# A change to a kernel

A Trainium2 kernel in Tile. Each change is traced through the code before it is run; then its result is given, and at the end why.

## The inputs

From the reference program:

~~~python
D_MODEL = 1024
BATCH = 1
SEQ = 1024
DEPTH = 1
N_HEADS = 8
HEAD_DIM = 64
ATT_WIDTH = N_HEADS * HEAD_DIM
PATTERNS = ((128, 1), (512, 4), (2048, 16))
SSM_GROUPS = 16
SSM_GROUP_CH = 16
SSM_WIDTH = SSM_GROUPS * SSM_GROUP_CH
SSM_STATE = 64
D_FF = 2048
CONV_W = 3
IN_WIDTH = 3 * ATT_WIDTH + SSM_WIDTH + 2 * D_MODEL
EPS = 1e-6
NEG_INF = -1e30
kernel_name = "gated_dilated_attn_s5_hybrid_block"
_drawn_inputs = setup_inputs
def setup_inputs(seed: int = 0) -> dict:
    key = jax.random.key(seed)
    ks = jax.random.split(key, 32)
    f32 = jnp.float32
    L, D, G, N, C = DEPTH, D_MODEL, SSM_GROUPS, SSM_STATE, SSM_GROUP_CH
    nrm = lambda k, shape, sc: jax.random.normal(k, shape, f32) * sc
    inp = {}
    inp["x"] = nrm(ks[0], (BATCH, SEQ, D), 1.0)
    inp["c"] = nrm(ks[1], (BATCH, D), 1.0)
    inp["w_ada"] = nrm(ks[2], (L, D, 6 * D), 0.5 * D ** -0.5)
    inp["b_ada"] = nrm(ks[3], (L, 6 * D), 0.02)
    inp["g_mix"] = 1.0 + nrm(ks[4], (L, D), 0.02)
    inp["w_in"] = nrm(ks[5], (L, D, IN_WIDTH), D ** -0.5)
    inp["b_gate"] = nrm(ks[6], (L, 2 * D), 0.02)
    inp["a_re"] = -0.5 + nrm(ks[7], (L, G, N), 0.01)
    inp["a_im"] = jnp.pi * jnp.arange(N, dtype=f32)[None, None, :] + nrm(ks[8], (L, G, N), 0.01)
    inp["log_dt"] = jax.random.uniform(ks[9], (L, G), f32, math.log(1e-3), math.log(1e-1))
    inp["b_re"] = nrm(ks[10], (L, G, N, C), (2 * C) ** -0.5)
    inp["b_im"] = nrm(ks[11], (L, G, N, C), (2 * C) ** -0.5)
    inp["c_re"] = nrm(ks[12], (L, G, C, N), (2 * N) ** -0.5)
    inp["c_im"] = nrm(ks[13], (L, G, C, N), (2 * N) ** -0.5)
    inp["d_skip"] = nrm(ks[14], (L, SSM_WIDTH), 1.0)
    inp["w_glu"] = nrm(ks[15], (L, SSM_WIDTH, SSM_WIDTH), SSM_WIDTH ** -0.5)
    inp["b_glu"] = nrm(ks[16], (L, SSM_WIDTH), 0.02)
    inp["w_proj_att"] = nrm(ks[17], (L, ATT_WIDTH, D), ATT_WIDTH ** -0.5)
    inp["w_proj_ssm"] = nrm(ks[18], (L, SSM_WIDTH, D), SSM_WIDTH ** -0.5)
    inp["w_out"] = nrm(ks[19], (L, D, D), D ** -0.5)
    inp["g_ffn"] = 1.0 + nrm(ks[20], (L, D), 0.02)
    inp["w_up"] = nrm(ks[21], (L, D, 2 * D_FF), D ** -0.5)
    inp["w_conv"] = nrm(ks[22], (L, CONV_W, D_FF), CONV_W ** -0.5)
    inp["b_conv"] = nrm(ks[23], (L, D_FF), 0.02)
    inp["w_down"] = nrm(ks[24], (L, D_FF, D), D_FF ** -0.5)
    inp["g_final"] = 1.0 + nrm(ks[25], (D,), 0.02)
    return inp
def setup_inputs(seed=0):
    import zlib
    import numpy as np
    out = dict(_drawn_inputs(seed))
    spreads = {}
    factors = {'b_ada': 3.139,
     'g_mix': 8.0,
     'b_gate': 8.0,
     'a_re': 64.0,
     'a_im': 64.0,
     'log_dt': 64.0,
     'b_re': 64.0,
     'b_im': 64.0,
     'c_re': 64.0,
     'c_im': 64.0,
     'b_glu': 30.879,
     'g_ffn': 8.0,
     'b_conv': 23.106,
     'g_final': 7.808}
    for name, (base, spread) in spreads.items():
        noise = np.random.default_rng([zlib.crc32(name.encode()), seed]).standard_normal(out[name].shape)
        drawn = base * np.exp(spread * noise) if base else spread * noise
        out[name] = __import__('jax').numpy.asarray(drawn.astype(out[name].dtype))
    for name, factor in factors.items():
        out[name] = (out[name] * factor).astype(out[name].dtype)
    return out
~~~

## The kernel

This version passes the check below. Parts that the changes do not touch are left out, as marked.

~~~python
import math
from contextlib import ExitStack
import numpy as np
import concourse.bass as bass
import concourse.tile as tile
from concourse import mybir
from concourse.masks import make_identity
F32 = mybir.dt.float32
R32 = mybir.dt.float32r
AF = mybir.ActivationFunctionType
OP = mybir.AluOpType
PSUM = bass.MemoryType.PSUM
P = 128
D = 1024
S = 1024
KT = D // P
HF = 512
NH = 8
HD = 64
G = 16
NS = 64
C = 16
T = 8
J = S // T
DFF = 2048
FT = DFF // P
EPS = 1e-6
BIG = 1e30
WARM = 26
DOTS = ((5, 3), (5, 6), (6, 1), (6, 3), (7, 2), (7, 2), (7, 3), (7, 5))
POOL_DOTS = (4,)
STATS = ((7, 0),)
A2PACE, A2AHEAD, A2DELAY = 8.0, 2, 0.0
LEAD, FILL_PACE, SCORE_PACE = 9, 1.55, 1.2
SLOW_PACE, LAST_PACE, SLOW_END = 1.52, 0.5, 60
S5_LAG, S5_Y = 2.0, 2.0
C_BADA, C_GMIX, C_GFFN, C_GFIN, C_BGATE, C_BGLU, C_BCONV, C_WCONV = 0, 48, 56, 64, 72, 88, 90, 106
NCOL = 154
TWO_PI = 2.0 * math.pi
PI_1 = 6.28125
PI_2 = float(np.float32(np.round((TWO_PI - PI_1) * 2 ** 20) / 2 ** 20))
PI_3 = TWO_PI - PI_1 - PI_2
MAGIC = 1.5 * 2.0 ** 23
PI_IN = 3.1415925
class Weights:
    def __init__(self, b, items):
# ... lines 47 to 56 stand in the diff
                break
            self.held[second] = self.nl
            if second:
                t = b.raw2.tile([P, 1024], F32, name="wraw2", tag="wraw2")
            else:
                t = b.raw.tile([P, 1024], F32, name="wraw", tag="wraw")
            b.nc.sync.dma_start(t[:, :cols], ap)
            self.raw[self.nl] = t
            self.nl += 1
    def _split_to(self, n):
        b, nc = self.b, self.b.nc
        while self.ns < min(n, len(self.items)):
            self.finish()
            self._load_to(self.ns + 1)
            cols = self.items[self.ns][1]
            raw = self.raw.pop(self.ns)
            if self.ns >= self.small and ((self.ns - self.small) % 3 == 0 or self.wide + 2 <= self.ns < self.wide + 4 or
                                          self.ns >= len(self.items) - 2):
                w = b.A([P, 2, 1024], R32, "whA")
            else:
                w = b.whl.tile([P, 2, 1024], R32, name="whl", tag="whl")
            self.done[self.ns] = w
            lo = nc.vector if self.small + 1 < self.ns < self.small + KT + 1 else nc.gpsimd
            self.ns += 1
            self.pending = self._parts(w, raw, cols, lo, 256 if self.slow else cols, self.ns)
            if self.slow:
                b.spawn(self.pending)
            else:
                self.finish()
    def _parts(self, w, raw, cols, lo, step, n):
        nc = self.b.nc
        for c in range(0, cols, step):
            cs = slice(c, c + step)
            nc.scalar.activation(w[:, 0, cs], raw[:, cs], AF.Copy)
            lo.tensor_sub(w[:, 1, cs], raw[:, cs], w[:, 0, cs].bitcast(F32))
            if c + step == cols:
                self._load_to(n + 2)
            yield 0.8
    def finish(self):
        if self.pending is not None:
            self.b.drain(self.pending)
            for _ in self.pending:
                pass
            self.pending = None
    def get(self, i):
        self._split_to(i + 1)
        if self.ns == i + 1:
            self.finish()
        return self.done.pop(i)
    def prefetch(self, n):
        self._split_to(n)
class Builder:
    def __init__(self, tc, I, O):
        self.tc, self.nc, self.I, self.O = tc, tc.nc, I, O
        self.clock = 0.0
        self.bg = []
    def unit(self, us):
        self.clock += us
        for t in list(self.bg):
            while t in self.bg and t[1] <= self.clock:
                try:
                    t[1] = self.clock + next(t[0])
                except StopIteration:
                    self.bg.remove(t)
    def spawn(self, gen, delay=0.0):
        self.bg.append([gen, self.clock + delay])
    def drain(self, *gens):
        for t in list(self.bg):
            if not gens or t[0] in gens:
                for _ in t[0]:
                    pass
                self.bg.remove(t)
        if self.bg and not gens:
            self.drain()
    def ps(self, tag):
        return self.psum.tile([P, HF], F32, name="ps_" + tag, tag=tag, bufs={"mm": 2, "s": 2, "t": 2, "o": 2}[tag])
    def A(self, shape, dt, name="pgA"):
        return self.pgA.tile(shape, dt, name=name, tag="A")
    def B(self, shape, dt, name="pgB"):
        return self.pgB.tile(shape, dt, name=name, tag="B")
    def tp(self, dt=F32, shape=None):
        return self.tpp.tile(shape or [P, HF], dt, name="tp", tag="tp")
    def mm3(self, ps, wh, wl, xh, xl, first, last):
        nc = self.nc
        nc.tensor.matmul(ps, wh, xh, start=first, stop=False)
        nc.tensor.matmul(ps, wh, xl, start=False, stop=False)
        nc.tensor.matmul(ps, wl, xh, start=False, stop=last)
    def group(self, ps, w, kt, X, hf, c0=0):
        for k in range(kt):
            xh, xl = X(k, hf)
# ... lines 147 to 152 stand in the diff
def body(tc, I, O, dbg=None):
    b = Builder(tc, I, O)
    nc = tc.nc
    with ExitStack() as ctx:
        ctx.enter_context(tc.manual_schedule())
        cst = ctx.enter_context(tc.tile_pool(name="cst", bufs=1))
        b.whl = ctx.enter_context(tc.tile_pool(name="whl", bufs=2))
        b.pgA = ctx.enter_context(tc.tile_pool(name="pgA", bufs=17))
        b.pgB = ctx.enter_context(tc.tile_pool(name="pgB", bufs=6))
        b.raw = ctx.enter_context(tc.tile_pool(name="raw", bufs=1))
        b.psum = ctx.enter_context(tc.tile_pool(name="psum", bufs=1, space=PSUM))
        b.dram = ctx.enter_context(tc.tile_pool(name="dram", bufs=1, space=bass.MemoryType.DRAM))
        cpage = b.A([P, 2, D], F32, "cpage")
        load_c(b, cpage[:, 0])
        cols = cst.tile([P, NCOL], F32, name="cols")
        nc.sync.dma_start(cols, I["cols"])
        b.cols = cols
        p1 = ExitStack()
        pg1 = p1.enter_context(tc.tile_pool(name="pg1", bufs=1))
        b.tpp = p1.enter_context(tc.tile_pool(name="tp1", bufs=3))
        xs = [b.B([P, S], F32, "xk") if k < 6 else pg1.tile([P, S], F32, name=f"x{k}") for k in range(KT)]
        spar = cst.tile([P, 3, G], F32, name="spar")
        items = []
        for p in range(1, 4):
            items += [(I["wq"][p], 1024), (I["wk"][p], 1024)]
        items += [(I["wus"][1], 1024)]
        i_att = len(items) + 5
        att_order = "g0 g1 g2 p0 p1 p2 g3 p3 g4 p4 g5 p5 g6 p6 g7 p7".split()
        for it in att_order:
            m = int(it[1])
            items += [(I["wga"][m], 1024) if it[0] == "g" else (I["wpa"][m], 512)]
        i_mrg = len(items)
        merge_order = "g0 g1 g2 glu g3 g4 p0 g5 p2 g6 p4 g7 p6".split()
        for it in merge_order:
            items += [(I["wglu"], 512) if it == "glu" else (I["wgs"][int(it[1])], 1024) if it[0] == "g" else
                      (I["wps"][int(it[1]) // 2], 512)]
# ... lines 189 to 202 stand in the diff
        b.nones = cst.tile([P, P], F32, name="nones")
        nc.vector.memset(b.nones, -1.0)
        b.epsc = cst.tile([P, 1], F32, name="epsc")
        nc.vector.memset(b.epsc, EPS)
        mod = cst.tile([P, 48], F32, name="mod")
        gs1 = cst.tile([P, KT], F32, name="gs1")
        gs2 = cst.tile([P, KT], F32, name="gs2")
        mcol = cst.tile([P, 16, 4], F32, name="mcol")
        csil = cpage[:, 1]
        nc.scalar.activation(csil, cpage[:, 0], AF.Silu)
        wps = b.ps("o")
        for _ in range(WARM):
            nc.tensor.matmul(wps[:, :P], b.nones, b.nones, start=True, stop=True)
        halves = [slice(0, HF), slice(HF, S)]
        rr = pg1.tile([P, S], F32, name="rr")
        rows, raws = {}, {}
        def load_row(j):
            if j % 2 == 0:
                page = b.A([P, 2, D], F32, "ada")
                rows[j], rows[j + 1] = page[:, 0], page[:, 1]
            nc.sync.dma_start(rows[j], I["wada"][j * P:(j + 1) * P])
        def load_w(i):
            t = b.raw.tile([P, 1024], F32, name="wraw", tag="wraw") if i % 2 else \
                pg1.tile([P, 1024], F32, name="wvx", tag="wvx")
            src = I["w0"][i] if i < 4 else I["wv"][i - 4]
            for cs in halves if i == 0 else [slice(0, 1024)]:
                nc.sync.dma_start(t[:, cs], src[:, cs])
            raws[i] = t
        def split_w(i):
            raw = raws.pop(i)
            w = b.whl.tile([P, 2, 1024], R32, name="whl", tag="whl") if i in (0, 1, 5) else b.A([P, 2, 1024], R32, "whA")
            for cs in halves if i == 0 else [slice(0, 1024)]:
                nc.scalar.activation(w[:, 0, cs], raw[:, cs], AF.Copy)
                nc.gpsimd.tensor_sub(w[:, 1, cs], raw[:, cs], w[:, 0, cs].bitcast(F32))
                if i == 0:
                    xg_hi(0, [halves[1]] if cs.start == 0 else [])
            return w
        def xg_hi(k, parts):
            if k not in xg:
                xg[k] = b.A([P, 2, S], R32, "xg")
            for hs in parts:
                nc.scalar.activation(xg[k][:, 0, hs], xs[k][:, hs], AF.Copy, scale=gs1[:, k:k + 1])
        def row_dot(j):
            row = rows.pop(j)
            if j in POOL_DOTS:
                nc.gpsimd.tensor_mul(row, row, csil)
                nc.scalar.activation(row, row, AF.Copy, accum_out=mod[:, j:j + 1])
            else:
                ada_dot(nc, mod, j, row, csil)
            if j >= KT:
                nc.vector.tensor_add(mod[:, j:j + 1], mod[:, j:j + 1], cols[:, j:j + 1])
        def load_x(k):
            load_row(KT + k)
            nc.sync.dma_start(xs[k], I["xT"][k])
# ... lines 257 to 260 left out
        nc.sync.dma_start(spar, I["spar"])
        sqp = b.A([P, 2, S], F32, "sq")
        b0 = {k: b.ps(tag) for k, tag in zip(((1, 0), (2, 0), (0, 0), (3, 0), (1, 1), (2, 1), (0, 1)),
                                             ("s", "s", "t", "t", "mm", "mm", "o"))}
        w0, xg = [], {}
        def prep_a(k):
            row_dot(KT + k)
            nc.vector.tensor_scalar(gs1[:, k:k + 1], mod[:, KT + k:KT + k + 1], 1.0, cols[:, C_GMIX + k:C_GMIX + k + 1],
                                    op0=OP.add, op1=OP.mult)
            if k == 0:
                xg_hi(0, halves[:1])
# ... lines 272 to 289 left out
        late = {}
        for fn, at in ((row_dot, DOTS), (stats, STATS)):
# ... lines 292 to 323 left out
        for e in range(2):
            page = b.A([P, 4, HF], F32, "t0")
# ... lines 326 to 379 left out
        def put_v(t):
            if not V:
                V.extend(b.A([P, 8, 2, P], R32, "V") for _ in range(4))
            src = vps[t].rearrange("p (h d) -> p h d", h=8)
# ... lines 384 to 422 left out
        for hf in range(2):
# ... lines 424 to 464 left out
                vps += [b.ps(t) for t in ("mm", "mm", "o", "o")]
# ... lines 466 to 491 left out
                    ps = b.ps("mm")
# ... lines 493 to 498 left out
            ps = b.ps("mm")
# ... lines 500 to 524 left out
                        ps = b.ps("mm")
# ... lines 526 to 532 left out
        W.slow = True
        attention(b, V, QK, Oat, pS, near, far, ident, mcol, fill)
        W.finish()
        W.slow = False
# ... lines 537 to 542 left out
        b.raw2 = ctx.enter_context(tc.tile_pool(name="raw2", bufs=1))
# ... lines 544 to 564 left out
        def gate_ssm(m, wg):
            if m % 2 == 0:
                page = b.A([P, 2, S], F32, "sg")
                sgs[m], sgs[m + 1] = page[:, 0], page[:, 1]
            sig = sgs[m]
            for hf in range(2):
                ps = b.ps("mm")
                b.run(b.group(ps, wg, KT, U, hf))
                nc.scalar.activation(sig[:, hf * HF:(hf + 1) * HF], ps, AF.Sigmoid,
                                     bias=cols[:, C_BGATE + KT + m:C_BGATE + KT + m + 1])
# ... lines 575 to 595 left out
        def gen_ada():
            order = list(range(16, 24)) + list(range(32, 40))
# ... lines 598 to 606 left out
        def add_bias(j0, j1):
            nc.vector.tensor_add(mod[:, j0:j1], mod[:, j0:j1], cols[:, C_BADA + j0:C_BADA + j1])
        def gen_ada2(j0, pace, ahead):
            page = b.A([P, 2, D], F32, "cpage")
            load_c(b, page[:, 0])
            ld = []
            def load():
                ld.append(b.A([P, 2, D], F32, "ada2"))
                wa = I["wada"]
                nc.sync.dma_start(ld[-1], bass.AP(tensor=wa.tensor, offset=wa.offset + (j0 + 2 * len(ld) - 2) * P * D,
                                                  ap=[[D, P], [P * D, 2], [1, D]]))
            for n in range(ahead):
                yield pace / 2
                load()
            yield 6.0
            c2 = silu_of(b, page)
            for n in range(4):
                if len(ld) < min(4, n + 1 + ahead):
                    load()
                for q in range(2):
                    yield pace / 2
                    ada_dot(nc, mod, j0 + 2 * n + q, ld[n][:, q], c2)
            add_bias(j0, j0 + 8)
        for n, it in enumerate(merge_order):
            w = W.get(iw + n)
            if it == "glu":
                b.drain()
                W.prefetch(iw + n + 2)
                s5.glu(w)
                cs = b.B([P, 2, HF], F32, "cs")
                csl = cs.rearrange("p a b -> p (a b)")
                load_c(b, csl)
                for hf in range(2):
                    t = b.tp()
                    nc.scalar.activation(t, cs[:, hf], AF.Sigmoid)
                    nc.vector.tensor_mul(cs[:, hf], cs[:, hf], t)
                b.spawn(gen_ada())
            elif it[0] == "g":
                W.prefetch(iw + n + 2)
                gate_ssm(int(it[1]), w)
            else:
# ... lines 648 to 651 left out
                W.prefetch(iw + n + 2)
                for m in range(2):
                    proj_ssm(int(it[1]) + m, w, m * 256)
                    if n == len(merge_order) - 1:
                        W.prefetch(iw + n + 3)
        b.drain()
        for fn in lows:
            fn()
        add_bias(16, 24)
        add_bias(32, 40)
        nc.vector.scalar_tensor_tensor(gs2, mod[:, 32:40], 1.0, cols[:, C_GFFN:C_GFFN + KT], op0=OP.add, op1=OP.mult)
        p3.close()
        zs.clear()
        u.clear()
        Tm.clear()
        if dbg == "merged":
            for m in range(KT):
                for q in range(2):
                    nc.sync.dma_start(O["dbg"][m, q], merged[m][:, q].bitcast(F32))
            nc.sync.dma_start(O["mod"], mod)
            return
        p5 = ctx.enter_context(tc.tile_pool(name="p5", bufs=3))
# ... lines 674 to 680 stand in the diff
        ga2 = gen_ada2(24, A2PACE, A2AHEAD)
        b.spawn(ga2, A2DELAY)
        def residual(ps, m, hs, gate):
            nc.vector.scalar_tensor_tensor(h[m][:, hs], ps, mod[:, gate + m:gate + m + 1], h[m][:, hs],
                                           op0=OP.mult, op1=OP.add)
            if m == 0:
                nc.scalar.activation(acc[:, hs], h[m][:, hs], AF.Square)
            elif m < KT - 1:
                sq = b.tp()
                nc.scalar.activation(sq, h[m][:, hs], AF.Square)
                nc.gpsimd.tensor_add(acc[:, hs], sq, acc[:, hs])
# ... lines 692 to 711 stand in the diff
                w = W.get(i)
                W.prefetch(i + 3)
                if hf == 0 and m + 2 < KT:
                    load_h(m + 2)
                ps = b.ps("mm" if m % 2 else "s")
# ... lines 717 to 788 stand in the diff
                    for k in range(FT):
                        i = i_dn + hf * 2 * KT + 2 * m + k // 8
                        if k % 8 == 0 and i not in ws:
                            if not tail:
                                ws.clear()
                            ws[i] = W.get(i)
                            W.prefetch(i + 3)
                        w = ws[i]
                        if hf == 0 and m == 0 and k + 3 < FT:
                            split_f(0, k + 3)
                        if hf == 0 and m == KT - 1 and k >= 2:
                            split_f(1, k - 2)
                        d = fs[hf, k // 2][:, k % 2]
                        kk = (k % 8) * P
                        b.mm3(ps, w[:, 0, kk:kk + P], w[:, 1, kk:kk + P], d[:, 0, c0:c1], d[:, 1, c0:c1], k == 0, k == FT - 1)
                        b.unit(0.65 / len(pieces))
                    if hf == 0 and m == KT - 1:
                        split_f(1, FT - 2)
                        split_f(1, FT - 1)
                    residual(ps, m, hs, 40)
                    if m == KT - 1:
                        b.spawn(final(b, h, acc, last[hs.start], hs, cols, O), 1.5 if tail else 5.0)
                del ws, w
                if m < KT - 1:
                    hs = halves[hf]
                    nc.scalar.activation(h[m][:, hs], h[m][:, hs], AF.Copy, scale=cols[:, C_GFIN + m:C_GFIN + m + 1])
        b.drain()
def final(b, h, acc, last, hs, cols, O):
    nc = b.nc
    rms_of(b, acc[:, hs], last)
    yield 0.5
    for m0 in (6, 0, 2, 4):
        out = b.A([P, 2, 256], F32, "out") if hs.start else None
        for m in (m0 + 1, m0):
            o = out[:, m - m0] if hs.start else h[m][:, hs]
            if m == KT - 1:
                nc.vector.scalar_tensor_tensor(o, h[m][:, hs], cols[:, C_GFIN + m:C_GFIN + m + 1], acc[:, hs],
                                               op0=OP.mult, op1=OP.mult)
            else:
                (nc.gpsimd if m in (0, 2, 6) else nc.vector).tensor_mul(o, h[m][:, hs], acc[:, hs])
# ... lines 829 to 834 left out
def rms_of(b, acc, last):
    ps = b.ps("o")[:, :acc.shape[-1]]
    b.nc.tensor.matmul(ps, b.nones, acc, start=True, stop=False)
    b.nc.tensor.matmul(ps, b.nones, last, start=False, stop=True)
    list(rsqrt_of(b, acc, ps))
def rsqrt_of(b, r, ps):
    nc = b.nc
    nc.scalar.activation(r, ps, AF.Abs_reciprocal_sqrt, bias=b.epsc, scale=-1.0 / D)
    t = b.tp()[:, :r.shape[-1]]
    nc.scalar.activation(t, r, AF.Square, scale=math.sqrt(0.5 / D))
    yield
    nc.vector.scalar_tensor_tensor(t, ps, -EPS * D, t, op0=OP.add, op1=OP.mult)
    nc.vector.scalar_tensor_tensor(r, t, 1.5, r, op0=OP.add, op1=OP.mult)
def mod_a(nc, hi, x, t, gs, r, sh):
    nc.vector.scalar_tensor_tensor(t, x, gs, r, op0=OP.mult, op1=OP.mult)
    nc.scalar.activation(hi, t, AF.Identity, bias=sh)
def mod_b(nc, hi, lo, t, sh):
    nc.vector.scalar_tensor_tensor(lo, t, sh, hi.bitcast(F32), op0=OP.add, op1=OP.subtract)
def load_c(b, t):
    c = b.I["c"]
    b.nc.sync.dma_start(t, bass.AP(tensor=c.tensor, offset=c.offset, ap=[[0, P], [1, D]]))
def silu_of(b, page):
# ... lines 857 to 859 left out
def ada_dot(nc, mod, j, a, csil):
    nc.vector.tensor_tensor_reduce(out=a, in0=a, in1=csil, op0=OP.mult, op1=OP.add, scale=1.0, scalar=0.0,
                                   accum_out=mod[:, j:j + 1])
# ... lines 863 to 870 left out
def s5_coefficients(nc, spar, pw, ff, AA, sc):
# ... lines 872 to 887 left out
    a.activation(hh, rr, AF.Sin, scale=0.5)
# ... lines 889 to 910 left out
    for n in (1, 2, 4):
        t0, t1 = sc[:, 0:n], sc[:, 4:4 + n]
        bc = [pw[:, i, n:n + 1].to_broadcast([P, n, G]) for i in range(2)]
# ... lines 914 to 922 left out
def attention(b, V, QK, Oat, pS, near, far, ident, mcol, fill):
# ... lines 924 to 931 left out
    def score(step, job, e, c):
        p, h2, j = job
        i = 2 * j + e
        if e == 0 and c == 0:
            hd = 2 * p + h2
# ... lines 937 to 949 left out
        ps = b.ps("s")
# ... lines 951 to 973 left out
    ops = {}
    def transpose(step, g):
        job, jj = blist[g]
        p, h2, j = job
        sl = st[job]
        tps = b.ps("t")
        o1 = (2 * j + 1) * P
        last = jj == j
        src = [2 * jj * P, o1 + 2 * jj * P]
        src += [o1 + (2 * jj + 1) * P] if last else [(2 * jj + 1) * P, o1 + (2 * jj + 1) * P]
        for n, o in enumerate(src):
            nc.tensor.transpose(tps[:, n * P:(n + 1) * P], sl[:, o:o + P], ident)
        w = len(src) * P
        pt = b.B([P, 2, HF], R32, "PT")
        nc.scalar.activation(pt[:, 0, :w], tps[:, :w], AF.Copy)
        later.setdefault(step + 1, []).insert(
            0, lambda: nc.vector.tensor_sub(pt[:, 1, :w], tps[:, :w], pt[:, 0, :w].bitcast(F32)))
        PT[g] = pt
    def pv(g):
# ... lines 993 to 998 left out
        last = jj == j
# ... lines 1000 to 1022 left out
        for fn in later.pop(g, []):
# ... lines 1024 to 1048 left out
class S5:
    def __init__(self, b, I, pw, ff, AA, ident, usd, pool, zs, cols):
        self.b, self.I, self.pw, self.ff, self.AA, self.ident, self.usd = b, I, pw, ff, AA, ident, usd
        self.pool, self.zs, self.cols = pool, zs, cols
        self.z, self.yd = {}, {}
    def chain(self, coeff):
        b, nc, I = self.b, self.b.nc, self.I
        v = nc.vector
        pw, ff, AA = self.pw, self.ff, self.AA
        bc = b.B([P, 4, G, C], F32, "bcraw")
# ... lines 1059 to 1082 left out
        def load_u8():
            for q in range(2):
                for t in range(T):
                    src = self.usd[q][:, t].rearrange("(g c) j -> c g j", c=C)
# ... lines 1087 to 1135 left out
        L, TP = {}, {}
# ... lines 1137 to 1142 left out
        def scan(q):
            gs = slice(8 * q, 8 * q + 8)
            for l, j0, cnt in sweep:
                d = 1 << l
                dst = L[q][:, :, j0::2 * d][:, :, :cnt]
                src = L[q][:, :, j0 - d::2 * d][:, :, :cnt]
# ... lines 1149 to 1192 left out
    def gelu(self, q):
# ... lines 1194 to 1204 left out
        w = b.B([P, S], F32, "gw")
        v.tensor_mul(w, ybf, ybf)
        v.tensor_scalar(w, w, 0.044715, 1.0, op0=OP.mult, op1=OP.add)
        v.tensor_mul(w, w, ybf)
        nc.scalar.activation(w, w, AF.Sigmoid, scale=2.0 * math.sqrt(2.0 / math.pi))
        v.tensor_mul(zf, ybf, w)
        zh = b.B([P, S], R32, "zh")
        zl = b.B([P, S], R32, "zl")
        zt = z.rearrange("p t j -> p j t")
        nc.scalar.activation(zh.rearrange("p (j t) -> p j t", t=T), zt, AF.Copy)
# ... lines 1215 to 1217 left out
    def glu(self, w):
        b, nc = self.b, self.b.nc
        X = lambda k, hf: (self.z[k][1][:, hf * HF:(hf + 1) * HF], self.z[k][2][:, hf * HF:(hf + 1) * HF])
        for m in range(2):
            pg = b.B if m == 0 else b.C
            oh = pg([P, S], R32, "zsh")
            ol = pg([P, S], R32, "zsl")
            for hf in range(2):
                ps = b.ps("mm")
                b.run(b.group(ps, w, 2, X, hf, c0=m * 256))
                sg = b.tp()
                nc.scalar.activation(sg, ps, AF.Sigmoid, bias=self.cols[:, C_BGLU + m:C_BGLU + m + 1])
                s3 = sg.rearrange("p (j t) -> p j t", t=T)
                nc.vector.tensor_mul(s3, s3, self.z[m][0].rearrange("p t j -> p j t")[:, hf * 64:(hf + 1) * 64])
                hs = slice(hf * HF, (hf + 1) * HF)
                nc.scalar.activation(oh[:, hs], sg, AF.Copy)
                nc.vector.tensor_sub(ol[:, hs], sg, oh[:, hs].bitcast(F32))
            self.zs[m, 0], self.zs[m, 1] = oh, ol
def pack_w(w, kt=None):
    K, Mc = w.shape
    return np.ascontiguousarray(w.reshape(K // P, P, Mc // P, P).transpose(2, 1, 0, 3).reshape(Mc // P, P, K))
def colpack(v):
    return v.reshape(-1, P).T
def bias_table():
    p = np.arange(P)[:, None]
    d = p - np.arange(S)[None] + (S - P)
    mult = (d <= 128).astype(np.int64) + ((d % 4 == 0) & (d <= 512)) + ((d % 16 == 0) & (d <= 2048))
    ok = (d >= 0) & (mult > 0)
    lm = np.log(np.maximum(mult, 1).astype(np.float64))
    out = np.empty((NH, P, S), np.float32)
# ... lines 1248 to 1250 left out
def layout(x, c, w_ada, b_ada, g_mix, w_in, b_gate, a_re, a_im, log_dt, b_re, b_im, c_re, c_im, d_skip,
           w_glu, b_glu, w_proj_att, w_proj_ssm, w_out, g_ffn, w_up, w_conv, b_conv, w_down, g_final):
    A = np.ascontiguousarray
    a = {}
    a["xT"] = A(x[0].T).reshape(KT, P, S)
    a["c"] = c
    a["wada"] = A(w_ada[0].T)
    win = w_in[0]
    aw = NH * HD
    w0 = np.concatenate([win[:, :P], win[:, aw:aw + P], win[:, 3 * aw:3 * aw + G * C]], axis=1)
    a["w0"] = A(w0.reshape(4, 2, P, 4 * P).transpose(0, 2, 1, 3)).reshape(4, P, 8 * P)
    a["wq"] = pack_w(win[:, :aw])
    a["wk"] = pack_w(win[:, aw:2 * aw])
    a["wv"] = A(win[:, 2 * aw:3 * aw].reshape(4, 2, P, aw).transpose(0, 2, 1, 3)).reshape(4, P, 2 * aw)
    a["wus"] = pack_w(win[:, 3 * aw:3 * aw + G * C])
    a["wga"] = pack_w(win[:, 3 * aw + G * C:3 * aw + G * C + D])
    a["wgs"] = pack_w(win[:, 3 * aw + G * C + D:])
    a["wpa"] = pack_w(w_proj_att[0])
    a["wps"] = A(pack_w(w_proj_ssm[0]).reshape(4, 2, P, 2 * P).transpose(0, 2, 1, 3)).reshape(4, P, 4 * P)
# ... lines 1270 to 1276 stand in the diff
    ld = np.broadcast_to(log_dt[0][:, None], (G, NS))
    a["spar"] = A(np.stack([st(a_re[0]), st(a_im[0]), st(ld)], axis=1))
    br, bi, cr, ci = (b_re[0].transpose(1, 0, 2), b_im[0].transpose(1, 0, 2),
                      c_re[0].transpose(2, 0, 1), c_im[0].transpose(2, 0, 1))
    a["sbc"] = A(np.stack([np.concatenate(v) for v in ((br, bi), (cr, ci), (ci, cr), (bi, br))], axis=1))
    a["dsk"] = A(d_skip[0].reshape(G, C).T)
    a["bt"] = bias_table()
    return a
def kernel(**inputs):
    import concourse.bacc as bacc
    from concourse.bass_utils import run_bass_kernel_spmd
    arrays = layout(**{k: np.asarray(v) for k, v in inputs.items()})
    nc = bacc.Bacc("TRN2", target_bir_lowering=False, num_devices=1)
    I = {k: nc.dram_tensor("in_" + k, v.shape, mybir.dt.from_np(v.dtype), kind="ExternalInput").ap()
         for k, v in arrays.items()}
    O = {"outT": nc.dram_tensor("outT", (KT, P, S), F32, kind="ExternalOutput").ap()}
    with tile.TileContext(nc) as tc:
        body(tc, I, O)
    nc.finalize()
    r = run_bass_kernel_spmd(nc, [{"in_" + k: v for k, v in arrays.items()}], core_ids=[0])
    return np.ascontiguousarray(r.results[0]["outT"].reshape(D, S).T)[None]
~~~

## The check

Each version is built for the chip and then run in the instruction-level simulator with its race detector on. The run must end, and the outputs must be finite and agree with the reference within bounds. A version can fail by a data race, a semaphore race, a deadlock, NaN or inf, wrong values, a read of memory that it has not written, or a refusal by the build. The simulator fills memory that was never written with NaN and refuses most reads of bytes that still belong to an earlier tile. Tile gives a tile its slot at its first write; tiles of one tag take their slots in the order in which the code first writes them, while other ready work may be reordered; a deadlock over slots is found when the kernel is built. The race detector takes semaphore waits and drains, with what follows from them, as order. Queue order serves between TensorE's matmuls and transposes, except in the row-tile case below; on another engine it does not order a compute instruction's write after an earlier compute instruction's read, whatever the distance. It also counts as data races, when nothing orders them, two engines on one PSUM bank and 32-partition quadrant, reads included; two matmuls from different row tiles of one tiling mode into one bank and quadrant; and two Pool instructions in which different Q7 cores both read or both write the same 16 partitions, the cores being counted from each operand's start partition. A wait on an engine's compute instruction covers its earlier compute instructions. Most reads of SBUF or PSUM bytes last written under another tensor's name are refused, padding included.

## Change 1, to the kernel above

~~~diff
--- before.py
+++ after.py
@@ -47,10 +47,10 @@
         self.b, self.items = b, items
         self.raw, self.done, self.nl, self.ns = {}, {}, 0, 0
         self.slow, self.pending, self.held, self.second = False, None, {}, 0
-        self.wide = len(items)
+        self.wide = self.limit = len(items)
     def _load_to(self, n):
         b = self.b
-        while self.nl < min(n, len(self.items)):
+        while self.nl < min(n, self.limit):
             ap, cols = self.items[self.nl]
             second = self.nl % 2 == 1 and self.nl >= self.second
             if self.held.get(second, -1) >= self.ns:
@@ -147,6 +147,12 @@
             self.mm3(ps, w[:, 0, c0 + k * P:c0 + (k + 1) * P], w[:, 1, c0 + k * P:c0 + (k + 1) * P],
                      xh, xl, k == 0, k == kt - 1)
             yield 0.65
+    def part(self, ps, w, x, first, last, c0=0):
+        for k in range(KT // 2):
+            xh, xl = x(k)
+            ws = slice(c0 + k * P, c0 + (k + 1) * P)
+            self.mm3(ps, w[:, 0, ws], w[:, 1, ws], xh, xl, first and k == 0, last and k == KT // 2 - 1)
+            self.unit(0.65)
     def run(self, gen):
         for us in gen:
             self.unit(us)
@@ -189,14 +195,13 @@
         i_out = len(items)
         items += [(I["wout"][m], 1024) for _ in range(2) for m in range(KT)]
         i_up = len(items)
-        for m in range(FT):
-            items += [(I["wup"][m], 1024), (I["wup"][FT + m], 1024)]
+        items += [(I["wup"][j], 1024) for j in (0, FT // 2, FT, FT + FT // 2)]
         i_dn = len(items)
         for _ in range(2):
             for m in range(KT):
                 items += [(I["wdn"][m][:, :1024], 1024), (I["wdn"][m][:, 1024:], 1024)]
         W = Weights(b, items)
-        W.wide, W.small = i_up, i_out
+        W.wide, W.small, W.limit = i_up, i_out, i_dn
         W.second = i_att
         ident = cst.tile([P, P], F32, name="ident")
         make_identity(nc, ident)
@@ -674,7 +679,18 @@
         b.tpp = ctx.enter_context(tc.tile_pool(name="tp5", bufs=4))
         b.E = lambda shape, dt, name: p5.tile(shape, dt, name=name, tag="E")
         acc = b.E([P, S], F32, "acc2")
-        u2 = [None] * KT
+        X, ops, diff = {}, {}, {}
+        def op_new(name):
+            ops[name] = [b.A([P, 2, 2, HF], R32, "op") for _ in range(2)]
+        def op(name):
+            t = ops[name]
+            return lambda k: (t[k // 2][:, k % 2, 0], t[k // 2][:, k % 2, 1])
+        def op_hi(name, k, src):
+            nc.scalar.activation(op(name)(k)[0], src, AF.Copy)
+        def op_lo(name, k, src, eng):
+            hi, lo = op(name)(k)
+            eng.tensor_sub(lo, src, hi.bitcast(F32))
+        hd = [b.dram.tile([P, S], F32, name=f"hd{k}") for k in range(KT)]
         def M(k, hf):
             return merged[k][:, 0, hf * HF:(hf + 1) * HF], merged[k][:, 1, hf * HF:(hf + 1) * HF]
         last = {}
@@ -692,20 +708,73 @@
             else:
                 last[hs.start] = b.tp()[:, :hs.stop - hs.start]
                 nc.scalar.activation(last[hs.start], h[m][:, hs], AF.Square)
-        def gen_u2(hf):
-            hs = slice(hf * HF, (hf + 1) * HF)
+        def norm2(k, hf, x):
+            hs = halves[hf]
+            nc.vector.scalar_tensor_tensor(x, h[k][:, hs], gs2[:, k:k + 1], acc[:, hs], op0=OP.mult, op1=OP.mult)
+            nc.scalar.activation(x, x, AF.Identity, bias=mod[:, 24 + k:25 + k])
+        def gen_u2a():
+            hs = halves[0]
             rms_of(b, acc[:, hs], last[hs.start])
             yield 0.5
-            ts = {}
-            for k in range(KT + 1):
-                if k < KT:
-                    if u2[k] is None:
-                        u2[k] = b.A([P, 2, S], R32, "u2")
-                    ts[k] = b.tp()
-                    mod_a(nc, u2[k][:, 0, hs], h[k][:, hs], ts[k], gs2[:, k:k + 1], acc[:, hs], mod[:, 24 + k:25 + k])
+            for q in range(2):
+                X[q, 0] = b.A([P, 4, HF], F32, "x")
+                op_new(f"{q + 1}1")
+            for n in range(KT + 1):
+                if n < KT:
+                    q, k = n // 4, n % 4
+                    norm2(n, 0, X[q, 0][:, k])
+                    op_hi(f"{q + 1}1", k, X[q, 0][:, k])
+                if n > 0:
+                    q, k = (n - 1) // 4, (n - 1) % 4
+                    op_lo(f"{q + 1}1", k, X[q, 0][:, k], nc.vector)
+                yield 3.0
+        def gen_u2b():
+            v = nc.vector
+            hs = halves[1]
+            rms_of(b, acc[:, hs], last[hs.start])
+            yield 0.5
+            for q in range(2):
+                X[q, 1] = b.A([P, 4, HF], F32, "x")
+            op_new("12")
+            op_new("22")
+            x11, x12, x21, x22 = [[X[q, e][:, k] for k in range(4)] for q in range(2) for e in range(2)]
+            for k in range(5):
+                if k < 4:
+                    for n, x in ((k, x12[k]), (k + 4, x22[k])):
+                        norm2(n, 1, x)
+                        nc.sync.dma_start(hd[n], h[n])
                 if k > 0:
-                    mod_b(nc, u2[k - 1][:, 0, hs], u2[k - 1][:, 1, hs], ts[k - 1], mod[:, 23 + k:24 + k])
-                yield 1.3 if hf else 3.0
+                    n = k - 1
+                    op_hi("12", n, x12[n])
+                    op_hi("22", n, x22[n])
+                    op_lo("12", n, x12[n], nc.vector)
+                    op_lo("22", n, x22[n], nc.gpsimd)
+                yield 2.6
+            op_new("T2")
+            for k in range(4):
+                v.tensor_sub(x11[k], x12[k], x11[k])
+                v.tensor_sub(x12[k], x22[k], x12[k])
+                v.tensor_sub(x22[k], x22[k], x11[k])
+                v.tensor_sub(x21[k], x21[k], x22[k])
+                op_hi("T2", k, x22[k])
+                op_lo("T2", k, x22[k], nc.gpsimd)
+                yield 2.6
+            diff.update(T1=x11, T3=x12, T4=x21)
+        def more(name):
+            op_new(name)
+            for k in range(4):
+                op_hi(name, k, diff[name][k])
+                op_lo(name, k, diff[name][k], nc.vector if k % 2 else nc.gpsimd)
+        def gen_ada1(j0, pace):
+            page = b.A([P, 2, D], F32, "ada1")
+            load_c(b, page[:, 0])
+            yield 6.0
+            nc.scalar.activation(page[:, 0], page[:, 0], AF.Silu)
+            for j in range(j0, j0 + 8):
+                nc.sync.dma_start(page[:, 1], I["wada"][j * P:(j + 1) * P])
+                yield pace
+                ada_dot(nc, mod, j, page[:, 1], page[:, 0])
+            add_bias(j0, j0 + 8)
         for hf in range(2):
             for m in range(KT):
                 i = i_out + hf * KT + m
@@ -717,72 +786,180 @@
                 b.run(b.group(ps, w, KT, M, hf))
                 residual(ps, m, halves[hf], 16)
             b.drain(ga2)
-            b.spawn(gen_u2(hf), 4.0 if hf else 7.5)
-        f = []
-        edge = cst.tile([P, 4, 2], F32, name="edge")
-        def X2(k, hf):
-            return u2[k][:, 0, hf * HF:(hf + 1) * HF], u2[k][:, 1, hf * HF:(hf + 1) * HF]
-        def conv_gate(m, hf, pa, pv):
+            if hf == 0:
+                ga2 = gen_ada1(40, 4.2)
+                b.spawn(ga2)
+            b.spawn(gen_u2b() if hf else gen_u2a(), 4.0 if hf else 7.5)
+        edge = cst.tile([P, 2, 2], F32, name="edge")
+        page = {}
+        spilled = range(5)
+        fd = [b.dram.tile([P, 2, S], F32, name=f"fd{r}") for r in spilled]
+        lag = []
+        def settle():
+            for fn in lag:
+                fn()
+            lag.clear()
+        def block(r, kind, e, hf, src):
+            m = r + e * FT // 2
+            c = page[r][:, e, halves[hf]]
+            if kind == 1:
+                nc.vector.tensor_mul(c, src, c)
+                return
             wc = [cols[:, C_WCONV + j * FT + m:C_WCONV + j * FT + m + 1] for j in range(3)]
-            bc = cols[:, C_BCONV + m:C_BCONV + m + 1]
-            c0 = b.tp()
-            nc.scalar.activation(c0, pa, AF.Identity, bias=bc, scale=wc[0])
-            e = edge[:, m % 4]
+            def late(c):
+                for j in (1, 2):
+                    nc.vector.scalar_tensor_tensor(c[:, :j], edge[:, e, 2 - j:], wc[j], c[:, :j], op0=OP.mult, op1=OP.add)
+            def act(c):
+                lag.append(lambda: nc.scalar.activation(c, c, AF.Silu))
+            nc.scalar.activation(c, src, AF.Identity, bias=cols[:, C_BCONV + m:C_BCONV + m + 1], scale=wc[0])
             if hf == 0:
-                nc.scalar.activation(e, pa[:, HF - 2:HF], AF.Copy)
+                nc.scalar.activation(edge[:, e], src[:, HF - 2:HF], AF.Copy)
             for j in (1, 2):
-                nc.vector.scalar_tensor_tensor(c0[:, j:], pa[:, :HF - j], wc[j], c0[:, j:], op0=OP.mult, op1=OP.add)
-                if hf == 1:
-                    nc.vector.scalar_tensor_tensor(c0[:, :j], e[:, 2 - j:], wc[j], c0[:, :j], op0=OP.mult, op1=OP.add)
-            nc.scalar.activation(c0, c0, AF.Silu)
-            nc.vector.tensor_mul(f[m // 2][:, m % 2, hf * HF:(hf + 1) * HF], pv, c0)
-        def up(m, hf, wa, wv_):
-            pa = b.ps("mm")
-            b.run(b.group(pa, wa, KT, X2, hf))
-            pv = b.ps("s")
-            b.run(b.group(pv, wv_, KT, X2, hf))
-            conv_gate(m, hf, pa, pv)
-        fs = {}
+                nc.vector.scalar_tensor_tensor(c[:, j:], src[:, :HF - j], wc[j], c[:, j:], op0=OP.mult, op1=OP.add)
+            if hf == 0:
+                act(c)
+                if e == 1 and r > 0:
+                    c = page[r][:, e, halves[1]]
+                    late(c)
+                    act(c)
+            elif e == 0 or r == 0:
+                late(c)
+                act(c)
+        def spill(r):
+            if r in spilled:
+                nc.sync.dma_start(fd[r], page[r])
+        NP = FT - 2
+        raws, half, scr = {}, {}, {}
+        count = [0]
+        def load_pair(n):
+            r, kind = 1 + n // 2, n % 2
+            raws[n] = [pool.tile([P, 1024], F32, name=tag, tag=tag) for pool, tag in ((b.raw, "wraw"), (b.raw2, "wraw2"))]
+            for e in range(2):
+                nc.sync.dma_start(raws[n][e], I["wup"][kind * FT + r + e * FT // 2])
+        def prep(n, name):
+            a11, a12, a21, a22 = [raws[n][e][:, q * HF:(q + 1) * HF] for e in range(2) for q in range(2)]
+            v = nc.vector
+            if name == "s2":
+                scr[n] = b.whl.tile([P, 4, HF], F32, name="scr", tag="whl")
+                v.tensor_add(scr[n][:, 0], a21, a22)
+                v.tensor_sub(scr[n][:, 1], scr[n][:, 0], a11)
+            elif name == "s3":
+                v.tensor_sub(scr[n][:, 2], a11, a21)
+            elif name == "s4":
+                v.tensor_sub(scr[n][:, 3], a12, scr[n][:, 1])
+            src = {"a11": a11, "a12": a12, "a22": a22}.get(name)
+            if src is None:
+                src = scr[n][:, int(name[1]) - 1]
+            w = (b.B if count[0] % 8 < 6 else b.E)([P, 2, HF], R32, "half")
+            count[0] += 1
+            nc.scalar.activation(w[:, 0], src, AF.Copy)
+            nc.gpsimd.tensor_sub(w[:, 1], src, w[:, 0].bitcast(F32))
+            half[n, name] = w
+            if name == "s4" and n + 1 < NP:
+                load_pair(n + 1)
+        early = {-8: [(load_pair, (0,))], 0: [(more, ("T3",))], 1: [(more, ("T1",))], 2: [(more, ("T4",))]}
+        for n in range(NP):
+            for name, at in zip(("a11", "a12", "s2", "s3", "s1", "a22", "s4"), (-3, -2, -2, -1, -1, 0, 1)):
+                early.setdefault(7 * n + at, []).append((prep, (n, name)))
+        def tick(p):
+            settle()
+            for q in sorted(k for k in early if k <= p):
+                for fn, a in early.pop(q):
+                    fn(*a)
+        ws = [W.get(i_up), W.get(i_up + 1)]
+        page[0] = b.A([P, 2, S], F32, "f")
+        W.prefetch(i_up + 4)
+        def ops2(q):
+            lo, hi = op(f"1{q + 1}"), op(f"2{q + 1}")
+            return lambda k, hf: lo(k) if k < KT // 2 else hi(k - KT // 2)
+        for hf in range(2):
+            for kind in range(2):
+                if hf == 0 and kind:
+                    ws += [W.get(i_up + 2), W.get(i_up + 3)]
+                for e in range(2):
+                    j = 2 * kind + e
+                    if hf:
+                        tick(2 * j - 8)
+                    settle()
+                    ps = b.ps("mm" if e else "s")
+                    b.run(b.group(ps, ws[j], KT, ops2(hf), hf))
+                    block(0, kind, e, hf, ps)
+        spill(0)
+        del ws
+        fr, fs = {}, {}
+        order = [5, 6, 0, 1, 2, 3, 4, 7]
+        def load_f(hf, q):
+            t = b.A([P, 2, 2, HF], F32, "fr")
+            for r in range(2 * q, min(2 * q + 2, len(spilled))):
+                nc.sync.dma_start(t[:, r % 2], fd[r][:, :, halves[hf]])
+                fr[hf, r] = t[:, r % 2]
         def split_f(hf, k):
             if k % 2 == 0:
                 fs[hf, k // 2] = b.A([P, 2, 2, HF], R32, "fs")
             d = fs[hf, k // 2][:, k % 2]
-            src = f[k // 2][:, k % 2, hf * HF:(hf + 1) * HF]
+            r, e = order[k // 2], k % 2
+            src = fr[hf, r][:, e] if r in spilled else page[r][:, e, halves[hf]]
             nc.scalar.activation(d[:, 0], src, AF.Copy)
             nc.vector.tensor_sub(d[:, 1], src, d[:, 0].bitcast(F32))
-        f += [b.A([P, 2, S], F32, "f")]
-        ws = [W.get(i_up), W.get(i_up + 1)]
-        W.prefetch(i_up + 4)
-        up(0, 0, *ws)
-        ws += [W.get(i_up + 2), W.get(i_up + 3)]
-        up(1, 0, *ws[2:])
-        for m in range(2):
-            up(m, 1, ws[2 * m], ws[2 * m + 1])
-            ws[2 * m] = ws[2 * m + 1] = None
-            W.prefetch(i_up + 6)
-        b.spawn(gen_ada2(40, 12.0, 2), 12.0)
-        for m in range(2, FT):
-            i = i_up + 2 * m
-            if m % 2 == 0:
-                f.append(b.A([P, 2, S], F32, "f"))
-            wa = W.get(i)
-            wv_ = W.get(i + 1)
-            W.prefetch(i + 3)
-            for hf in range(2):
-                if m == FT - 1 and hf == 1:
-                    split_f(0, 0)
-                    split_f(0, 1)
-                up(m, hf, wa, wv_)
-            W.prefetch(i + 4)
+        def reload_h(m):
+            h[m] = b.B([P, S], F32, "h") if m < 6 else b.E([P, S], F32, "h")
+            nc.sync.dma_start(h[m], hd[m])
+        def next_weights():
+            W.limit = len(items)
+            W.prefetch(i_dn + 2)
+        end = 7 * NP
+        for p, fn, a in ((-6, next_weights, ()), (-5, load_f, (0, 0)), (-4, load_f, (0, 1)), (-3, load_f, (0, 2)),
+                         (-2, reload_h, (0,)), (-2, reload_h, (1,)), (-1, split_f, (0, 0)), (-1, split_f, (0, 1)),
+                         (0, split_f, (0, 2))):
+            early.setdefault(end + p, []).append((fn, a))
+        prods = {"M1": ("a11", "11"), "M2": ("a12", "21"), "M6": ("s2", "T2"), "M7": ("s3", "T3"), "M5": ("s1", "T1"),
+                 "M4": ("a22", "T4"), "M3": ("s4", "22")}
+        for n in range(NP):
+            r, kind = 1 + n // 2, n % 2
+            for q, (name, (a, o)) in enumerate(prods.items()):
+                tick(7 * n + q)
+                ps = b.ps("mst"[q % 3].replace("m", "mm"))
+                b.part(ps, half.pop((n, a)), op(o), True, True)
+                if name == "M1":
+                    t = b.tp()
+                    nc.scalar.activation(t, ps, AF.Copy)
+                elif name == "M2":
+                    if kind == 0:
+                        page[r] = b.A([P, 2, S], F32, "f")
+                    c11 = b.tp()
+                    nc.vector.tensor_add(c11, ps, t)
+                    block(r, kind, 0, 0, c11)
+                elif name == "M6":
+                    nc.vector.tensor_add(t, ps, t)
+                elif name == "M7":
+                    u3 = b.tp()
+                    nc.vector.tensor_add(u3, ps, t)
+                elif name == "M5":
+                    c22 = b.tp()
+                    nc.vector.tensor_add(c22, ps, u3)
+                    nc.vector.tensor_add(t, ps, t)
+                    block(r, kind, 1, 1, c22)
+                elif name == "M4":
+                    nc.vector.tensor_add(u3, ps, u3)
+                    block(r, kind, 1, 0, u3)
+                else:
+                    nc.vector.tensor_add(t, ps, t)
+                    block(r, kind, 0, 1, t)
+                    if kind:
+                        spill(r)
+        tick(end)
+        settle()
+        assert not early and not half
         b.drain()
-        u2 = None
-        for k in range(2, 3):
-            split_f(0, k)
         for hf in range(2):
             for m in range(KT):
                 tail = hf == 1 and m == KT - 1
                 pieces = [slice(HF, HF + 256), slice(HF + 256, S)] if tail else [halves[hf]]
                 ws = {}
+                if hf == 0 and m + 2 < KT:
+                    reload_h(m + 2)
+                if hf == 0 and 2 <= m < 5:
+                    load_f(1, m - 2)
                 for hs in pieces:
                     c0, c1 = hs.start - hf * HF, hs.stop - hf * HF
                     ps = b.ps("mm" if m % 2 else "s")[:, :c1 - c0]
@@ -1270,7 +1447,8 @@
     a["wglu"] = A(pack_w(w_glu[0]).transpose(1, 0, 2)).reshape(P, 512)
     a["wout"] = pack_w(w_out[0])
     a["wup"] = pack_w(w_up[0])
-    a["wdn"] = pack_w(w_down[0])
+    rounds = [5, 6, 0, 1, 2, 3, 4, 7]
+    a["wdn"] = pack_w(w_down[0].reshape(2, FT // 2, P, D)[:, rounds].transpose(1, 0, 2, 3).reshape(DFF, D))
     a["cols"] = A(np.concatenate([colpack(v) for v in (b_ada[0], g_mix[0], g_ffn[0], g_final, b_gate[0], b_glu[0],
                                                        b_conv[0], w_conv[0].reshape(-1))], axis=1))
     st = lambda v: np.tile(v.T, (2, 1))
~~~

### Trace

1. Hunks in order.
 - `Weights`: new `limit` caps `_load_to`.
 - `Builder.part`: four-block products through `mm3`.
 - Items: the up projection shrinks to four items, and `W.limit = i_dn`.
 - `X`, `ops`, `diff` on tag A; `hd` in DRAM.
 - `norm2`, `gen_u2a`, `gen_u2b`, `more` replace `gen_u2`; `gen_ada1` replaces `gen_ada2(40…)`.
 - `edge` becomes [P,2,2]; `block`, `lag`, `fd` spills.
 - `load_pair`/`prep`: raw, whl, B and E tags; schedule `early`/`tick`.
 - Seven-product loop on PSUM tags mm, s, t.
 - `load_f`, `split_f`, `reload_h`; `wdn` rows permuted.

2. Weight limit. Does `W` take the raw slots that `load_pair` uses? `_load_to` stops at i_dn. `W.prefetch(i_up + 4)` splits all four up items before `load_pair(0)` at `tick(-8)`. With small = i_out, wide = i_out+16, splits i_up and i_up+1 go to whl (16%3=1, 17%3=2), and i_up+2, i_up+3 to A. `next_weights` lifts the limit at position 92. There `early[92]` holds `prep(13,"s4")` first, the last reader of `raws[13]`, since the prep loop filled that key earlier. The `held` values are all below `ns`, so no break leaves `raw.pop` empty.

3. Algebra. `prep` gives s1=a21+a22, s2=s1-a11, s3=a11-a21, s4=a12-s2. `gen_u2b` turns x11 into T1=B12-B11, x12 into T3=B22-B12, x22 into T2=B22-T1, x21 into B21-T2. Is the last sign wrong? Winograd subtracts A22(T2-B21); here M4 uses the negated operand and `u3 = ps + u3` adds it, so it agrees. M2: c11=M1+M2. M6: t=M1+M6. M7: u3=t+M7. M5: c22=u3+M5, then t+=M5. M4: c21. M3: t+M3=c12. The destinations `block(r,kind,0,0)`, `(1,1)`, `(1,0)`, `(0,1)` match. Slices `q*HF` of a packed [P,1024] row are the K halves, and `part` indexes four 128-blocks of a [P,2,512] half.

4. Are operands ready in trace order? `gen_u2a` starts at 7.8 us into the second output-projection half; at 3.25 us a step, n=8 falls near 34.5 of 41.6 us. `gen_u2b` starts at 4.55 us; its k=4 step falls by 18.2 us, and hf=1 starts at 20.8 us. T2 and `diff.update` finish by about 34.5 us at the slowest rounding, before hf=1 ends at 41.6. `more("T3")` runs at `tick(0)` after that. T3 is needed at q=3, T1 at q=4, T4 at q=5; they are made at ticks 0, 1, 2.

5. `gen_ada1`: 0.65 + 6.5 + 8·4.55 = 43.55 us, longer than 41.6. Does its page overlap the new tiles? `b.drain(ga2)` now names this generator and runs before `gen_u2b` is spawned, so mod 40..47 and the page are finished. Gate columns 24..31 were drained after hf=0, before `gen_u2a` was spawned.

6. Tag A, 17 slots of 8 KiB. Second output half, taking `merged` as eight A pages (its allocation is left out): merged 8, ada1 1, x 2, ops 4, one whA: 16. After merged is dead: x 4, ops 11/21/12/22 8, page0 1, whA 2, T2 2: exactly 17. At `tick(0)` op "12", X[1,1] and both whA are dead: x 3, ops 6, T2 2, T3 2, spilling page0 1: 14. Steady state: seven operands hold 14, leaving three pages. Pages 1 to 4 are spilled in turn; 5, 6, 7 stay: 17. Position 92: op "11" is dead after 91, so 12+3+whA = 16. Each later load follows another dead operand. `split_f` at 97 finds op 22 (2), pages 3, fr 3, whA 1. Down m=0 reaches 8 fs + 3 pages + whA = 12. At m=7, eight fs plus 3 pages plus 3 fr plus whA is 15, and each new fs follows a dead one. Do Python references such as `raws[n]` or `scr[n]` hold slots? The Bass and Tile rule ties a release to all accessors, so the retained dictionaries do not count.

7. B and E slots. Halves alternate six B, two E; index i needs i-8 consumed. `a11` of n has index 7n at position 7n-3, and index 7n-8 was consumed at 7n-8. E holds acc2 throughout, leaving two. h is stored to `hd` in `gen_u2b`, and its later uses are the reloads, under new tiles. The first three halves are written at `tick(-2)`, well after those stores. Reloads at 96 meet only two live B halves (indices 96 and 97), and h6, h7 return to E at m=4, 5. The placement of the first h is in left-out lines; `reload_h` shows m<6 in B.

8. Raw, whl, tp, PSUM. `load_pair(n+1)` is emitted at 7n+1, after `a22` (7n) and `s4` read the raws. `scr[n+1]` starts at 7n+5, `scr[n]` ends at 7n+1: two whl slots suffice, and at `tick(-2)` the whl users `ws[0]`, `ws[1]` have already been multiplied. tp: t, c11, u3, c22 are four, with four bufs; c11 dies first. PSUM tags mm, s, t take two banks each, unchanged, with at most one PSUM operand per Vector instruction and none on Pool.

9. Convolution. Round r>0 meets (e1,hf1) before (e1,hf0). Is the edge read too early? For hf=1, e=1, r>0 neither branch runs `late`. (1,0) writes `edge[:, 1]` and then runs `late` on half 1 and both `act`s. (0,1) follows (0,0), which wrote `edge[:, 0]`. `edge[:, e, 2 - j:]` has j elements, matching `c[:, :j]`. Does the multiply precede SiLU? `lag` is emptied by `settle` in the next `tick`, before the next kind's block. In round 0, e=1 is settled before j=2. `act(c)` binds its own `c`, so rebinding inside `block` is harmless. The inner `late` shadows the outer dictionary only there.

10. Written before read. All four quarters of `page[r]` are written and multiplied before `spill(r)` at M3 of kind 1; page 0 is spilled after its two halves. `load_f(0,2)` writes only r=4, and r=5 reads `page[5]`. `fr` and `hd` reads follow the DRAM writes under the same tile names, which Tile tracks. Feature order: `rounds` transposed gives block 2k+e = order[k]+8e, equal to `split_f`'s r and e.

11. Ends. 98 halves are produced and popped, and key `end` is consumed by `tick(end)`, so the assertion holds. `split_f` (0,0), (0,1), (0,2) precede the loop's k+3.

12. Accuracy. One Winograd level adds sums of a few comparable terms while keeping the three hi/lo products; growth is a small factor. The Trainium skill does not say what float32r keeps. Some risk remains here.

13. Weighing: no certain fault was met. The tightest place is tag A at 17 of 17 when T2 is written, closed by the earlier death of merged and the drained `gen_ada1`. The riskiest new access is the late edge fix on half 1, closed by `if e == 1 and r > 0`. Remaining risks are a slot deadlock from unseen holders, and precision. The forecast is a pass.

Verdict before the run: it passes the check (chance of passing: 84 in 100).

### Result

The version passed the check.

## Why change 1 passed

A near version deadlocked:

~~~text
DeadlockException: Deadlock detected!
Tile tp_6016 (needed by I-6017, InstTensorTensor from kernel.py::887) is waiting for a slot of tag 'tp' (without tag= or offset=, a tile's tag is its name) of pool 'tp5' (bufs=4); all of that tag's slots are held by tp_5842, tp_5897, tp_5954, tp_6001.
Tile ps_t_6109 (needed by I-6110, InstMatmult from kernel.py::141) is waiting for a slot of tag 't' of pool 'psum' (bufs=2); all of that tag's slots are held by ps_t_6023, ps_t_6067.
If the tiles on a line above must be live at the same time, raise bufs= for their tag or give some of them another tag.
  line 1483, in kernel: with tile.TileContext(nc) as tc:
~~~

From that version to this one (the hunks that bear on the fault; 5 others are left out):

~~~diff
--- before.py
+++ after.py
@@ -870,33 +870,21 @@
         page[0] = b.A([P, 2, S], F32, "f")
         W.prefetch(i_up + 4)
-        firsts = []
-        for kind in range(2):
-            if kind:
-                ws += [W.get(i_up + 2), W.get(i_up + 3)]
-            for e in range(2):
-                j = 2 * kind + e
-                ps = b.ps("mm")
-                settle()
-                b.part(ps, ws[j], op("11"), True, True)
-                firsts.append(b.tp())
-                nc.scalar.activation(firsts[j], ps, AF.Copy)
-                ps = b.ps("s")
-                settle()
-                b.part(ps, ws[j], op("21"), True, True, HF)
-                t = b.tp()
-                nc.vector.tensor_add(t, ps, firsts[j])
-                block(0, kind, e, 0, t)
-        for kind in range(2):
-            for e in range(2):
-                j = 2 * kind + e
-                tick(2 * j - 8)
-                ps = b.ps("t")
-                b.part(ps, ws[j], op("T1"), True, False)
-                tick(2 * j - 7)
-                b.part(ps, ws[j], op("22"), False, True, HF)
-                nc.vector.tensor_add(firsts[j], ps, firsts[j])
-                block(0, kind, e, 1, firsts[j])
+        def ops2(q):
+            lo, hi = op(f"1{q + 1}"), op(f"2{q + 1}")
+            return lambda k, hf: lo(k) if k < KT // 2 else hi(k - KT // 2)
+        for hf in range(2):
+            for kind in range(2):
+                if hf == 0 and kind:
+                    ws += [W.get(i_up + 2), W.get(i_up + 3)]
+                for e in range(2):
+                    j = 2 * kind + e
+                    if hf:
+                        tick(2 * j - 8)
+                    settle()
+                    ps = b.ps("mm" if e else "s")
+                    b.run(b.group(ps, ws[j], KT, ops2(hf), hf))
+                    block(0, kind, e, hf, ps)
         spill(0)
-        del ws, firsts
+        del ws
         fr, fs = {}, {}
         order = [5, 6, 0, 1, 2, 3, 4, 7]
~~~

Round 0 of the up projection is where the near version broke. It needs both `HF` halves of four weight blocks, while tag `tp` of pool `tp5` has four slots. The passing version's own code for that round writes no `tp` tile (only the background `gen_u2b` takes one, in `rsqrt_of`): `b.run(b.group(ps, ws[j], KT, ops2(hf), hf))` sums all eight K blocks in one PSUM bank, and `block(0, kind, e, hf, ps)` reads the bank straight into `page[0]`.

The near version appended one `b.tp()` per `j` to `firsts`, read each in the same trip for `t`, and still needed each in a second loop. At `j = 3` all four slots were held by `firsts`, and `t = b.tp()` needed a fifth. The message fits: tp_6016, needed by an InstTensorTensor, waits while tp_5842, tp_5897, tp_5954 and tp_6001 hold every slot. The adds `nc.vector.tensor_add(firsts[j], ps, firsts[j])` and the calls `block(0, kind, e, 1, firsts[j])`, after which they could be released, come later. The `ps_t` line is likely the same stall: the first two `t` banks of the second loop await those adds, and the third finds no slot.

In the seven-product loop at most three of `t`, `c11`, `u3`, `c22` are needed at once: after `M5`, `t`, `u3` and `c22`. The rule is the slot rule of Tile, with the count taken from the code and the message.

The trace in hindsight. The forecast was right. Step 8 came nearest with "t, c11, u3, c22 are four, with four bufs"; it covers the product loop and does not ask what round 0 holds in `tp`, where the near version stuck. Step 13 named the edge fix as riskiest, so its reasons reached the real risk only in part.

One step is false: step 5 says "Gate columns 24..31". `norm2` uses those as `bias=mod[:, 24 + k:25 + k]`; `residual` takes its gates from 16 and 40. The ordering stated there still holds.

Step 6 rested on eight A pages for `merged`, and step 7 on the first placement of `h`, both in left-out lines. The pass settles the slot and accuracy doubts of steps 12 and 13 for the simulator; a chip run is not run.

To carry over. When a change splits an accumulated product into partial results kept for a later loop, count the tiles of their tag that stay live at the last trip of the first loop, plus the temporary that trip still writes, against `bufs`.
